# Hybrid layer: attention heads and gated delta rule, with gated output

A Trainium2 kernel in Tile, and a series of changes to it. Each change is traced through the code, then its result is given.

The kernel projects 1024 tokens with matmuls on split high and low fp32r parts, runs eight attention heads and four gated delta-rule heads, then normalizes, gates and projects the result in eight blocks of 128 tokens. Each phase after the setup and the q projection is a Python generator, and `interleave` steps the ready generator of lowest priority number while `Model` simulates the engines. PE instructions stay in traced order; for V, A, G and S the model picks an order by readiness and priority, and `add_manual_dep` chains each engine's instructions in it. In the model a write waits for the recorded users of its reused slot and until the first operation of the tag's previous tile has begun. Intermediates pass through DRAM tiles such as `qk_s`, `gate_s` and `og_s`, and Tile supplies the semaphores.

## The inputs

The reference program's inputs, by name, type and shape:

~~~text
x: float32 [1, 1024, 1024]
norm1_w: float32 [1, 1024]
w_in: float32 [1, 1024, 4104]
sb_norm_w: float32 [1, 64]
gdn_conv_w: float32 [1, 4, 1536]
gdn_A_log: float32 [1, 4]
gdn_dt_bias: float32 [1, 4]
gdn_norm_w: float32 [1, 128]
w_out: float32 [1, 1024, 1024]
final_norm_w: float32 [1024]
~~~

## The kernel

This version passes the check below. Parts that the changes do not touch are left out, as marked.

~~~python
import heapq
from contextlib import ExitStack
import numpy as np
import concourse.bass as bass
import concourse.tile as tile
from concourse import mybir
from concourse.masks import make_identity
F32 = mybir.dt.float32
F32R = mybir.dt.float32r
I32 = mybir.dt.int32
AF = mybir.ActivationFunctionType
ALU = mybir.AluOpType
AX = mybir.AxisListType
MARK = None
P = 128
T = 1024
D = 1024
NB = T // P
NK = D // P
SBH = 8
SBD = 64
GH = 4
EPS = 1e-6
ORDER = "v0 v1 G0 k0 G1 G2 k1 G3 z0 k2 z1 z2 k3 z3 z4 z5 z6 z7".split()
XRB = 8
AP0 = 10
NWIN = 4
WARM = 7
RSB = 4
NSV = 0
DV = 0
AB = 2
LAG = 1
GQ = 100
KQ = 100
G0Q = 1
TK = 6
PACT = 1
HOP = 130
HOPX = 190
HOPP = 200
VG, VA, VF, VO = 0, 10, 20, 15
def _rsqrt(V, pool, y, a, n, tag):
    u = pool.tile([P, n], F32, tag=tag, name=tag) if pool else tag
    V.tensor_scalar(y.bitcast(I32), a.bitcast(I32), -0.5, float(0x5F3759DF), ALU.mult, ALU.add)
    for _ in range(3):
        V.scalar_tensor_tensor(u, y, -0.5, y, ALU.mult, ALU.mult)
        V.tensor_tensor(u, u, a, ALU.mult)
        r = V.scalar_tensor_tensor(y, u, 1.5, y, ALU.add, ALU.mult)
    return r
# ... lines 51 to 56 left out
class Op:
    def __init__(self, eng, ins, cost, prio, seq, table):
        self.eng, self.ins, self.cost, self.prio, self.seq, self.table = eng, ins, cost, prio, seq, table
        self.waits, self.ready, self.end, self.users, self.followers, self.begun = 0, 0.0, None, [], [], False
class Region:
    def __init__(self, shape, space, before):
        self.free = int(np.prod(shape[1:]))
        self.space = space
        n = 1 if space == bass.MemoryType.PSUM else 4 * self.free if space == "SB" else -(-self.free * shape[0] // 16)
        self.writer = np.full(n, -1, np.int64)
        self.mark = np.zeros(n, bool)
        self.reads, self.ops, self.before, self.prev = [], [], before, None
# ... lines 69 to 84 left out
    def idle(self, now):
        return all(o.end is not None and o.end <= now for o in self.ops)
class Pool:
    def __init__(self, ck, pool, space="SB", before=()):
        self.ck, self.pool, self.space, self.before = ck, pool, space, list(before)
        self.slots, self.all, self.last = {}, [], {}
    def tile(self, shape, dtype, name, tag=None, bufs=1):
        if tag is None:
            t = self.pool.tile(shape, dtype, name=name)
        else:
            t = self.pool.tile(shape, dtype, tag=tag, bufs=bufs, name=name)
        key = tag or name
        slots = self.slots.setdefault(key, [])
        before = list(self.before)
        if len(slots) == bufs:
            old = next((r for r in slots if r.idle(self.ck.now)), slots[0])
            slots.remove(old)
            before += old.ops
        r = Region(shape, self.space, before)
        r.prev = self.last.get(key)
        self.last[key] = r
        slots.append(r)
        self.all.append(r)
        self.ck.regions[t.tensor.name] = r
        return t
    def room(self, tag, bufs):
        slots = self.slots.get(tag, ())
        return len(slots) < bufs or any(r.idle(self.ck.now) for r in slots)
    def ops(self):
        return [o for r in self.all for o in r.ops]
class Model:
    def __init__(self, nc, engines):
        self.nc = nc
        self.now, self.events, self.seq = 0.0, [], 0
        self.regions = {}
        self.heads = {e: [] for e in "VAGS"}
        self.busy = {e: False for e in "VAGS"}
        self.order = {e: [] for e in "VAGS"}
        self.pe, self.pe_busy, self.table, self.dma = [], False, None, 0.0
        self.prio, self.label = 0, ""
        for e, real in engines.items():
            setattr(self, e, Recorder(self, e, real))
    def at(self, t, f, *args):
        self.seq += 1
        heapq.heappush(self.events, (t, self.seq, f, args))
# ... lines 130 to 133 left out
    def record(self, eng, ins, outs, inputs, cost, table):
# ... lines 135 to 137 left out
        for ap in outs + inputs:
# ... lines 139 to 145 left out
            if any(ap is o for o in outs):
                r.mark[ids] = True
                keep = []
                for o, rids in r.reads:
                    if o.end is not None and o.end + 500 < self.now:
                        continue
                    if r.mark[rids].any():
                        deps[id(o)] = o
                    keep.append((o, rids))
                r.reads = keep
                r.mark[ids] = False
                r.writer[ids] = len(r.ops)
                for o in r.before:
                    deps[id(o)] = o
                if r.prev and r.prev.ops:
                    first = r.prev.ops[0]
                    if first.begun:
                        r.prev = None
                    else:
                        first.followers.append(op)
                        op.waits += 1
                if r.before and all(o.end is not None and o.end + 500 < self.now for o in r.before):
                    r.before = []
            else:
                if r.space == bass.MemoryType.PSUM:
                    for o, _ in r.reads:
                        if o.eng != eng:
                            deps[id(o)] = o
                r.reads.append((op, ids))
            r.ops.append(op)
        for d in deps.values():
            if d is op or (d.eng == "P" and eng == "P"):
                continue
            if d.end is None:
                d.users.append(op)
                op.waits += 1
            else:
                op.ready = max(op.ready, d.end + self.hop(d, op))
        if eng == "P":
            self.pe.append(op)
            self.pull()
        elif not op.waits:
            self.at(max(self.now, op.ready), self.arrive, op)
        return op
    def hop(self, d, op):
        return HOPP if op.eng == "P" else HOP if d.eng == op.eng else HOPX
    def begin(self, op):
        op.begun = True
        for u in op.followers:
            self.wake(u, self.now)
    def wake(self, u, t):
        u.waits -= 1
        u.ready = max(u.ready, t)
        if not u.waits:
            if u.eng != "P":
                self.at(max(self.now, u.ready), self.arrive, u)
            elif u is self.pe[0]:
                self.pull()
    def finish(self, op):
        op.end = self.now
        for u in op.users:
            self.wake(u, op.end + self.hop(op, u))
        self.at(op.end + HOPP, lambda: None)
    def arrive(self, op):
        heapq.heappush(self.heads[op.eng], (op.prio, op.seq, op))
        if not self.busy[op.eng]:
            self.start(op.eng)
    def start(self, eng):
        if not self.heads[eng]:
            return
        op = heapq.heappop(self.heads[eng])[2]
        self.busy[eng] = True
        self.order[eng].append(op)
# ... lines 219 to 229 left out
    def done(self, op):
# ... lines 231 to 233 left out
        self.start(op.eng)
    def pull(self):
        if self.pe and not self.pe_busy and not self.pe[0].waits:
            self.pe_busy = True
            self.begin(self.pe[0])
            self.at(max(self.now, self.pe[0].ready) + self.pe[0].cost, self.pe_done)
# ... lines 240 to 244 left out
class Recorder:
    def __init__(self, model, eng, real):
        self.model, self.eng, self.real = model, eng, real
    def __getattr__(self, name):
# ... lines 249 to 261 left out
        return call
def cost(eng, name, args, kw):
    size = lambda ap: int(np.prod(ap.shape[1:]))
    n = size(args[0])
# ... lines 266 to 283 left out
class Stream:
    def __init__(self, gen, prio, other):
        self.gen, self.prio, self.other = gen, prio, other
        self.waits, self.gate = [], None
    def ready(self, ck):
        if self.gate and not self.gate():
            return False
        return all(o.end is not None and o.end + HOPP <= ck.now for o in self.waits)
def interleave(ck, room, streams):
    while streams:
        now = []
        if not ck.pe:
            free = room()
            now = [s for s in streams if (free or s.prio >= 100) and s.ready(ck)]
        if not now:
            if not ck.events:
                raise RuntimeError("streams wait for each other")
            ck.advance()
            continue
        s = min(now, key=lambda q: q.prio)
        s.gate, s.waits = None, []
        ck.prio = s.other
        try:
            r = next(s.gen)
        except StopIteration:
            streams.remove(s)
            continue
        if callable(r):
            s.gate = r
        elif isinstance(r, Stream):
            streams.append(r)
        elif r is not None:
            s.waits = r if isinstance(r, list) else [r]
    while ck.events:
        ck.advance()
def block(tc, xT_d, x_d, n1_d, wE_d, wQ_d, wC_d, conv_d, alog_d, dtb_d, mixw_d, wo_d, fnw_d, out_d):
    nc = tc.nc
    ck = Model(nc, {"V": nc.vector, "A": nc.scalar, "G": nc.gpsimd, "P": nc.tensor, "S": nc.sync})
    V, A, G, TE, S = ck.V, ck.A, ck.G, ck.P, ck.S
    def mark(label, d=""):
        ck.label = label
    with ExitStack() as top:
        top.enter_context(tc.manual_schedule(engines={mybir.EngineType.PE}))
        def open_pool(name, space="SB", ctx=top, before=(), **kw):
            if space != "SB":
                kw["space"] = getattr(bass.MemoryType, space)
            return Pool(ck, ctx.enter_context(tc.tile_pool(name=name, bufs=1, **kw)), space, before)
# ... lines 331 to 333 left out
        def pst(tag, bufs):
            return ps.tile([P, 512], F32, tag=tag, bufs=bufs, name=tag)
# ... lines 336 to 339 left out
        ident = cst.tile([P, P], F32, name="ident")
        make_identity(nc, ident)
        one = cst.tile([P, 1], F32, name="one")
        V.memset(one, 1.0)
        n1 = cst.tile([P, NK], F32, name="n1")
        conv = cst.tile([P, 12, 4], F32, name="conv")
        mixw = cst.tile([P, NK], F32, name="mixw")
        alog = cst.tile([P, GH], F32, name="alog")
        dtb = cst.tile([P, GH], F32, name="dtb")
        x0 = cst.tile([P, 4, 16], F32, name="x0")
        low = cst.tile([P, 1], F32, name="low")
        rstd = cst.tile([P, NB], F32, name="rstd")
        rs8 = cst.tile([P, NB], F32, name="rs8")
        rbc = cst.tile([P, T], F32, name="rbc")
        rsg = cst.tile([P, GH, NB], F32, name="rsg")
        gsc = {n: cst.tile([P, GH, NB], F32, name=n) for n in ("beta", "cum", "eg", "neg", "egl", "kd")}
        qk_s = dr.tile([8, 2, P, T], F32R, name="qk_s")
        v_s = dr.tile([NB, P, SBH, 2, SBD], F32R, name="v_s")
        gate_s = dr.tile([NK, P, T], F32, name="gate_s")
        o_s = dr.tile([NB, P, 512], F32, name="o_s")
        og_s = dr.tile([NB, P, GH, P], F32, name="og_s")
        cum_s = dr.tile([2, GH, NB, P], F32, name="cum_s")
        dt_s = dr.tile([GH, 2, P, 4, P], F32, name="dt_s")
        xd0 = dr.tile([16, 16], F32, name="xd0")
        xds = [dr.tile([16 * 1024 + 528], F32, name=f"xd{i}") for i in range(2)]
# ... lines 365 to 368 left out
        xh = px.tile([P, NK, T], F32R, name="xh")
        xl = px.tile([P, NK, T], F32R, name="xl")
# ... lines 371 to 373 left out
        class Columns:
            def __init__(self, e):
                self.e, self.raw, self.hl = e, [], []
            def load(self):
                for u in range(2):
                    r = pr.tile([P, 512], F32, tag="wer", bufs=2, name="wer")
                    S.dma_start(r, wE_d[self.e, :, u * 512:u * 512 + 512])
                    self.raw.append(r)
            def split(self):
                r = self.raw[len(self.hl)]
                h = pr.tile([P, 4, P], F32R, tag="weh", bufs=3, name="weh")
                l = pr.tile([P, 4, P], F32R, tag="wel", bufs=3, name="wel")
                hf = h.rearrange("p k e -> p (k e)")
                on_v = len(nsplit) < NSV
                nsplit.append(h)
                A.activation(hf, r, AF.Copy)
                (V if on_v else G).tensor_tensor(l.rearrange("p k e -> p (k e)"), r, hf.bitcast(F32), ALU.subtract)
                self.hl.append((h, l))
        def mm3(out, lh, ll, rh, rl, start, stop):
            TE.matmul(out, lh, rh, start=start, stop=False)
            TE.matmul(out, lh, rl, start=False, stop=False)
            TE.matmul(out, ll, rh, start=False, stop=stop)
        def q_evac(pt, i, half):
            t = s0.tile([P, 2, 512], F32, tag="xr", bufs=XRB, name="xq")
            hi, lo = t[:, 0, :], t[:, 1, :]
            A.activation(hi.bitcast(F32R), pt, AF.Copy)
            V.tensor_tensor(lo.bitcast(F32R), pt, hi, ALU.subtract)
            S.dma_start(qk_s[i, :, :, half * 512:(half + 1) * 512].rearrange("a p t -> p a t").bitcast(F32), t)
        mark("q")
        chl = []
        for tag, bufs in (("kh", 1), ("kl", 1), ("q2", 1), ("v2a", 2), ("v2a", 2), ("cc", 2), ("cc", 2), ("sg3", 1)):
            chl.append(at_.tile([P, 2, 520], F32R, tag=tag, bufs=bufs, name="chl"))
        sm = at_.tile([P, 768], F32, tag="sg2", name="sm")
# ... lines 407 to 413 left out
        for k in range(NK):
            w = s0.tile([P, 512], F32, tag="wcr", bufs=3, name="wq")
            wh = s0.tile([P, 512], F32R, tag="wqh", bufs=2, name="wqh")
            wl = s0.tile([P, 512], F32R, tag="wql", bufs=2, name="wql")
            xr = s0.tile([P, T], F32, tag="xr", bufs=XRB, name="xr")
# ... lines 419 to 435 left out
        for b in range(NB):
            xr = s0.tile([P, T], F32, tag="xr", bufs=XRB, name="xr")
            S.dma_start(xr, x_d[b * P:(b + 1) * P, :])
            A.activation(xr, xr, AF.Square, accum_out=ssx[:, b:b + 1])
            wc = s0.tile([P, 520], F32, tag="wcr", bufs=3, name="wcr")
# ... lines 441 to 451 left out
        def v_evac(pt, b, col, h0):
            src = pt[:, col:col + 256].rearrange("p (h d) -> p h d", d=SBD)
            v2 = at_.tile([P, 4, 2, SBD], F32R, tag=("al", "ah")[b % 2], bufs=AB, name="v2e")
            A.activation(v2[:, :, 0, :], src, AF.Copy, scale=rstd[:, b:b + 1])
            V.scalar_tensor_tensor(v2[:, :, 1, :], src, rstd[:, b:b + 1], v2[:, :, 0, :].bitcast(F32), ALU.mult, ALU.subtract)
            S.dma_start(v_s[b, :, h0:h0 + 4, :, :].bitcast(F32), v2.bitcast(F32))
        V.memset(ones, 1.0)
        G.affine_select(triu, ones, pattern=[[1, P]], compare_op=ALU.is_ge, fill=0.0, base=0, channel_multiplier=-1)
        def row_scale():
            dgs = []
            for g in range(4):
                if g % 2 == 0:
                    rp = pz()
                dg = at_.tile([P, 2, P], F32, tag="o2", bufs=2, name="dg")
                V.tensor_tensor(dg, ident.unsqueeze(1).to_broadcast([P, 2, P]),
                                rstd[:, 2 * g:2 * g + 2].unsqueeze(2).to_broadcast([P, 2, P]), ALU.mult)
                gs = slice(256 * (g % 2), 256 * (g % 2) + 256)
                TE.matmul(rp[:, gs], ones, dg.rearrange("p b t -> p (b t)"), start=True, stop=True)
                if g % 2:
                    V.tensor_copy(rbc[:, 256 * g - 256:256 * g + 256], rp)
                yield
                mark("rs")
        S.dma_start(xd0, ident[0:16, 0:16])
        S.dma_start(x0.rearrange("p r i -> p (r i)"),
                    xd0.rearrange("(g r) i -> g (r i)", g=4).unsqueeze(0).to_broadcast([32, 4, 64]))
        V.tensor_reduce(low, ident.rearrange("p (q u i) -> p q u i", u=2, i=16)[:, :, 1, :], AX.XY, ALU.add)
        V.memset(zero, 0.0)
        for t in xds:
# ... lines 480 to 483 left out
        xinv = [gd.tile([P, 4, P], F32, name=f"xinv{i}") for i in range(2)]
        w64 = gd.tile([64, 4, 64], F32, name="w64")
        xs = gd.tile([P, 4, 32], F32, name="xs")
# ... lines 487 to 491 left out
        def values(part):
            cs = slice(264 * part, 264 + 256 * part)
            n = 264 - 8 * part
            for b in range(NB):
                if part == 0 and b == RSB:
                    yield from row_scale()
                yield lambda: ps.room("pp", 2)
                mark(f"v{part}")
                bs = slice(b * P, (b + 1) * P)
                pt = pp()
                for k in range(NK):
                    mm3(pt[:, 0:n], xh[:, k, bs], xl[:, k, bs], chl[k][:, 0, cs], chl[k][:, 1, cs], k == 0, k == NK - 1)
                    if k % 2 and k < NK - 1:
                        yield
                        mark(f"v{part}")
                if part == 0:
                    V.tensor_scalar(ga[:, b, :], pt[:, 0:8], rstd[:, b:b + 1], None, ALU.mult)
                v_evac(pt, b, 8 - 8 * part, 4 * part)
                yield
            flags[f"v{part}"] = True
            if part == 1:
                yield lambda: "dec" in flags
                flags["sp"] = True
        def decays():
            mark("dec")
            n32 = GH * NB
            V.tensor_tensor(xg, ga[:, :, 4:8].rearrange("p c h -> p h c"), dtb.unsqueeze(2).to_broadcast([P, GH, NB]), ALU.add)
            V.scalar_tensor_tensor(ab, xg, -1.0, xg, ALU.mult, ALU.max)
            A.activation(ug, ab, AF.Exp, scale=-1.0)
            A.activation(ea, alog, AF.Exp)
            V.tensor_scalar(y1, ug, 2.0, None, ALU.add)
            V.reciprocal(y1, y1)
            V.tensor_tensor(y1, y1, ug, ALU.mult)
            V.tensor_tensor(y2, y1, y1, ALU.mult)
            V.tensor_scalar(hn, y2, 1.0 / 17.0, 1.0 / 15.0, ALU.mult, ALU.add)
            for c in (13.0, 11.0, 9.0, 7.0, 5.0, 3.0, 1.0):
                V.tensor_tensor(hn, hn, y2, ALU.mult)
                V.tensor_scalar(hn, hn, 1.0 / c, None, ALU.add)
            V.tensor_tensor(hn, hn, y1, ALU.mult)
            V.tensor_scalar(xg, xg, 0.0, None, ALU.max)
            V.scalar_tensor_tensor(hn, hn, 2.0, xg, ALU.mult, ALU.add)
            r = V.scalar_tensor_tensor(hn, hn, -1.0, ea.unsqueeze(2).to_broadcast([P, GH, NB]), ALU.mult, ALU.mult)
            hf = hn.rearrange("p h c -> p (h c)")
            yield r
            mark("dec")
            gp = pz()
            TE.matmul(gp[:, 0:n32], triu, hf, start=True, stop=True)
            TE.matmul(gp[:, n32:2 * n32], ones, hf, start=True, stop=True)
            cum = gsc["cum"]
            fl = lambda t: t.rearrange("p h c -> p (h c)")
            V.tensor_copy(fl(cum), gp[:, 0:n32])
            V.tensor_copy(gl, gp[:, n32:2 * n32])
            A.activation(fl(gsc["eg"]), fl(cum), AF.Exp)
            A.activation(fl(gsc["egl"]), gl, AF.Exp)
            V.tensor_tensor(gl, gl, fl(cum), ALU.subtract)
            V.tensor_scalar(gl, gl, 0.0, None, ALU.min)
            A.activation(fl(gsc["kd"]), gl, AF.Exp)
            yield V.tensor_scalar(gsc["neg"], gsc["eg"], -1.0, None, ALU.mult)
            mark("dec")
            ct = pz()
            TE.transpose(ct[0:n32, 0:P], fl(cum), ident)
            TE.transpose(ct[0:n32, P:2 * P], fl(gsc["eg"]), ident)
            cs = at_.tile([P, 2 * P], F32, tag="al", bufs=AB, name="cs")
            V.tensor_copy(cs[0:n32], ct[0:n32, 0:2 * P])
            S.dma_start(cum_s.rearrange("a h c j -> (h c) a j"), cs[0:n32].rearrange("p (a j) -> p a j", a=2))
            yield
            mark("dec")
            for h in range(GH):
                for g in range(2):
                    hc = slice(4 * g, 4 * g + 4)
                    cb = gd.tile([P, 4, P], F32, tag="kn", bufs=3, name="cb")
                    S.dma_start(cb, cum_s[0, h, hc].partition_broadcast(P))
                    dt = gd.tile([P, 4, P], F32, tag="dt", bufs=2, name="dt")
                    (V if DV else G).tensor_tensor(dt, cb, cum[:, h, hc].unsqueeze(2).to_broadcast([P, 4, P]), ALU.subtract)
                    G.affine_select(dt, dt, pattern=[[0, 4], [1, P]], compare_op=ALU.is_ge, fill=-1e4, base=0, channel_multiplier=-1)
                    A.activation(dt, dt, AF.Exp)
                    S.dma_start(dt_s[h, g], dt)
                    yield
                    mark("dec")
            A.activation(gsc["beta"], ga[:, :, 0:4].rearrange("p c h -> p h c"), AF.Sigmoid)
            flags["dec"] = True
        def k_evac(i):
            def evac(pt, half):
                hs = slice(half * 512, (half + 1) * 512)
                lo = pr.tile([P, 512], F32R, tag="kt", bufs=2, name="kt")
                kt = lo.bitcast(F32)
                V.tensor_tensor(kt, pt, rbc[:, hs], ALU.mult)
                hi = pr.tile([P, 512], F32R, tag="sqh", bufs=1, name="sqh")
                A.activation(hi, kt, AF.Copy)
                G.tensor_tensor(lo, kt, hi.bitcast(F32), ALU.subtract)
                S.dma_start(qk_s[4 + i, 0, :, hs].bitcast(F32), hi.bitcast(F32))
                return S.dma_start(qk_s[4 + i, 1, :, hs].bitcast(F32), lo.bitcast(F32))
            return evac
        def z_evac(i):
            def evac(pt, half):
                hs = slice(half * 512, (half + 1) * 512)
                zt = pr.tile([P, 512], F32, tag="kt", bufs=2, name="zt")
                V.tensor_tensor(zt, pt, rbc[:, hs], ALU.mult)
                zs = pr.tile([P, 512], F32, tag="sqh", bufs=1, name="zs")
                A.activation(zs, zt, AF.Sigmoid)
                G.tensor_tensor(zt, zt, zs, ALU.mult)
                return S.dma_start(gate_s[i, :, hs], zt)
            return evac
        def g_evac(h, kind):
            if kind == 1:
                gst[h] = dict(kq=[])
            if kind == 2:
                gst[h]["vt"] = gd.tile([P, NB, P], F32, tag="vt", name="vt")
            wv = conv[:, 4 * kind + h, :]
            last = []
            def evac(pt, half):
                pre = gd.tile([P, 515], F32, tag="pre", bufs=2, name="pre")
                if half == 0:
                    G.memset(pre[:, 0:3], 0.0)
                else:
                    V.tensor_copy(pre[:, 0:3], last[0][:, 512:515])
                last.append(pre)
                V.tensor_tensor(pre[:, 3:515], pt, rbc[:, half * 512:(half + 1) * 512], ALU.mult)
                ac = gd.tile([P, 512], F32, tag="ac", name="ac")
                A.activation(ac, pre[:, 0:512], AF.Copy, scale=wv[:, 0:1])
                for i in range(1, 4):
                    V.scalar_tensor_tensor(ac, pre[:, i:i + 512], wv[:, i:i + 1], ac, ALU.mult, ALU.add)
                sg = pre[:, 0:512]
                A.activation(sg, ac, AF.Sigmoid)
                if kind == 1:
                    gst[h]["kq"].append(gd.tile([P, 4, 2, P], F32, tag="kq", bufs=5, name="kq"))
                if kind == 2:
                    dst = gst[h]["vt"][:, 4 * half:4 * half + 4, :]
                else:
                    dst = gst[h]["kq"][half][:, :, 1 - kind, :]
                return G.tensor_tensor(dst, ac.rearrange("p (c t) -> p c t", c=4),
                                       sg.rearrange("p (c t) -> p c t", c=4), ALU.mult)
            return evac
        def projections():
# ... lines 626 to 632 left out
            def take():
                for n, (name, ok) in enumerate(todo):
                    if ok():
                        del todo[n]
                        if name[0] == "v":
                            return name, None
                        e = {"k": 0, "z": 16}.get(name[0])
                        e = 4 + 4 * int(name[2]) + int(name[1]) if name[0] == "G" else e + int(name[1])
                        cols = Columns(e)
                        cols.load()
                        return name, cols
                return None
            def split(nxt, n):
                while nxt and nxt[1] and len(nxt[1].hl) < n:
                    nxt[1].split()
            nxt = take()
            split(nxt, 2)
            while nxt:
                name, cols = nxt
                if name[0] == "v":
                    nxt = take()
                    split(nxt, 2)
                    yield from values(int(name[1]))
                    continue
                fill.prio = {"G": GQ if int(name[1]) > G0Q else 100, "k": KQ}.get(name[0], 100)
                mark(name)
                for half in range(2):
                    hs = slice(half * 512, (half + 1) * 512)
                    yield lambda: ps.room("pp", 2)
                    mark(name)
                    pt = pp()
                    for k in range(NK):
                        n = 8 * half + k
                        if n == TK:
                            nxt = take()
                        if n == TK + 5:
                            split(nxt, 1)
                        if n == 12:
                            split(nxt, 2)
                        h, l = cols.hl[k // 4]
                        mm3(pt, h[:, k % 4, :], l[:, k % 4, :], xh[:, k, hs], xl[:, k, hs], k == 0, k == NK - 1)
                        if k < NK - 1:
                            yield
                            mark(name)
                    if half == 0:
                        if name[0] == "G":
                            ev = g_evac(int(name[1]), int(name[2]))
                        else:
                            ev = {"k": k_evac, "z": z_evac}[name[0]](int(name[1]))
                    if half and name[0] == "G" and name[1] > "1":
                        yield lambda: f"c{2 * int(name[1]) - 4}" in flags
                        mark(name)
                    flags[name if half else name + ".0"] = ev(pt, half)
                    yield
                    mark(name)
# ... lines 688 to 696 left out
            yield flags[name]
        def delta_pre():
            yield lambda: "v0" in flags
            yield from decays()
            for h in range(GH):
                for g in range(2):
                    u = 2 * h + g
                    yield from until(f"G{h}2" if g else f"G{h}2.0")
                    yield lambda: (u < 2 or f"i{u - 2}" in flags) and (u < 3 or f"c{u - 3}" in flags)
                    yield from gdn_pre(h, g)
        def delta_solve(g):
            for h in range(GH):
                u = 2 * h + g
                yield from until(f"p{u}")
                yield from gdn_inv(h, g)
                flags[f"i{u}"] = True
        def delta_scan():
            for h in range(GH):
                for g in range(2):
                    u = 2 * h + g
                    yield lambda: f"i{u}" in flags
                    yield from until(f"q{u}")
                    yield from gdn_chain(h, g)
                    flags[f"c{u}"] = True
            flags["g"] = True
        def gdn_pre(h, g):
# ... lines 723 to 725 left out
            kn = gd.tile([P, 4, P], F32, tag="kn", bufs=3, name="kn")
            ss = gd.tile([P, 2, 4], F32, tag="ss", name="ss")
            cb = gd.tile([P, 4, P], F32, tag="cb", name="cb")
            S.dma_start(cb, cum_s[1, h, cs].partition_broadcast(P))
            dt = gd.tile([P, 4, P], F32, tag="dt", bufs=2, name="dt")
            S.dma_start(dt, dt_s[h, g])
            mark(f"gp{h}")
            for which in range(2):
# ... lines 734 to 737 left out
                for j in range(4):
                    jk = gd.tile([P, P], F32, tag="gjk", name="gjk")
# ... lines 740 to 746 left out
            rr = gd.tile([P, 2, 4], F32, tag="rr", bufs=3, name="rr")
            _rsqrt(V, gd, rr.rearrange("p a c -> p (a c)"), ss.rearrange("p a c -> p (a c)"), 8, "rru")
            r2b = gd.tile([P, 4], F32, tag="r2b", bufs=3, name="r2b")
            V.tensor_tensor(r2b, rr[:, 0, :], rr[:, 0, :], ALU.mult)
            V.tensor_tensor(r2b, r2b, gsc["beta"][:, h, cs], ALU.mult)
            mr2b = gd.tile([P, 4], F32, tag="mr2b", name="mr2b")
            r = V.tensor_scalar(mr2b, r2b, -1.0, None, ALU.mult)
            nk = gd.tile([P, 4], F32, tag="nk", name="nk")
            V.tensor_tensor(nk, ss[:, 0, :], rr[:, 0, :], ALU.mult)
            r2k = gd.tile([P, 4], F32, tag="r2k", bufs=3, name="r2k")
            V.tensor_tensor(r2k, r2b, gsc["kd"][:, h, cs], ALU.mult)
            yield r
            nkv = gd.tile([P, 4, P], F32, tag="nkv", bufs=3, name="nkv")
            nm = dt
            at = gd.tile([P, 4, P], F32, tag="at", bufs=3, name="at")
# ... lines 762 to 785 left out
        def gdn_inv(h, g):
# ... lines 787 to 789 left out
            X, W = xinv[g], w64
            bd = dr.tile([16, 32, 32], F32, tag="bd", bufs=2, name="bd")
# ... lines 792 to 795 left out
            br = gd.tile([P, 16, 32], F32, tag="br", name="br")
# ... lines 797 to 802 left out
            for i in range(1, 16):
                tm = gd.tile([P, 4, 16], F32, tag="tm", name="tm")
# ... lines 805 to 810 left out
            xc = gd.tile([P, 4, 32], F32, tag="xc", bufs=2, name="xc")
# ... lines 812 to 815 left out
            wc = gd.tile([P, 4, 32], F32, tag="wc", bufs=2, name="wc")
# ... lines 817 to 824 left out
            yt = gd.tile([P, 4, 32], F32, tag="yt", name="yt")
# ... lines 826 to 851 left out
            y1 = gd.tile([P, 4, 32], F32, tag="yt", name="y1")
# ... lines 853 to 875 left out
            y2 = gd.tile([P, 4, 64], F32, tag="yt", name="y2")
# ... lines 877 to 885 left out
        def gdn_chain(h, g):
# ... lines 887 to 889 left out
            X = xinv[g]
            sso = gd.tile([P, 4], F32, tag="sso", name="sso")
            s_prev = gst[h].get("state")
            pend = []
            for j in range(4):
# ... lines 895 to 900 left out
                else:
                    TE.matmul(ks, kq[:, j, 0, :], s_prev, start=True, stop=True)
                    xc = gd.tile([P, P], F32, tag="xct", bufs=2, name="xct")
# ... lines 904 to 906 left out
                vr = gd.tile([P, P], F32, tag="vr", bufs=2, name="vr")
                r = None
                if c < NB - 1:
                    v2 = gd.tile([P, P], F32, tag="v2", bufs=2, name="v2")
# ... lines 911 to 914 left out
                if c < NB - 1:
                    ds = pz()[:, 0:P]
                    TE.matmul(ds, kn[:, j, :], v2, start=True, stop=True)
                    s_new = gd.tile([P, P], F32, tag="state", bufs=3, name="state")
                    if c == 0:
                        t_s = V.tensor_copy(s_new, ds)
                    else:
                        t_s = V.scalar_tensor_tensor(s_new, s_prev, gsc["egl"][:, h, c:c + 1], ds, ALU.mult, ALU.add)
                    yield
                if pend:
                    yield pend.pop()()
                def out(c=c, j=j, s_in=s_prev, vr=vr):
                    mark(f"gc{h}")
                    ob = pz()[:, 0:P]
                    if c > 0:
                        TE.matmul(ob, kq[:, j, 1, :], s_in, start=True, stop=False)
                    TE.matmul(ob, at[:, j, :], vr, start=(c == 0), stop=True)
                    oe = gd.tile([P, P], F32, tag="goe", bufs=2, name="goe")
                    A.activation(oe, ob, AF.Copy)
                    S.dma_start(og_s[c, :, h, :], oe)
                    jk = gd.tile([P, P], F32, tag="gjk", name="gjk")
                    A.activation(jk, ob, AF.Square, accum_out=sso[:, j:j + 1])
                    return t_s
# ... lines 938 to 944 left out
            t0 = gd.tile([P, 4], F32, tag="t0", name="t0")
# ... lines 946 to 952 left out
        def attention():
            yield lambda: "sp" in flags
            for i in range(2):
                ccs.append(at_.tile([P, T + 1], F32, tag="cc", bufs=2, name="cc"))
                V.memset(ccs[i][:, T:T + 1], 1.0)
            for h in range(SBH):
                yield lambda: f"k{h // 2}" in flags
                mark(f"a{h}")
                kh = at_.tile([P, T], F32R, tag="kh", name="kh")
                kl = at_.tile([P, T], F32R, tag="kl", name="kl")
                q2 = at_.tile([P, T], F32R, tag="q2", name="q2")
                v2 = at_.tile([P, NB, P], F32R, tag="v2a", bufs=2, name="v2a")
                i, r = h // 2, slice((h % 2) * 64, (h % 2) * 64 + 64)
                loads = [S.dma_start(q2.bitcast(F32), qk_s[i, :, r, :].bitcast(F32))]
                for n, t in enumerate((kh, kl)):
                    loads.append(S.dma_start(t.bitcast(F32), qk_s[4 + i, n, r, :].unsqueeze(0).to_broadcast([2, SBD, T]).bitcast(F32)))
                S.dma_start(v2.bitcast(F32), v_s[:, :, h].rearrange("b s u d -> s b (u d)").bitcast(F32))
                hd[h] = (q2, kh, kl, v2)
                yield loads
                for w in range(4):
                    tok = f"w{w}"
                    yield lambda: busy[tok] == 0 and len([1 for v in busy if v[0] == "w" and busy[v]]) < NWIN
                    busy[tok] = 1
                    yield Stream(window(h, w, tok), AP0 + 0.01 * (4 * h + w), VA + 0.01 * (4 * h + w))
                    yield lambda: f"s{h}{w}" in flags
            yield lambda: f"e{SBH - 1}3" in flags
        def window(h, w, tok):
            q2, kh, kl, v2 = hd[h]
            sg2 = at_.tile([P, 2, 256 * (w + 1)], F32, tag=f"sg{w}", name="sg")
# ... lines 982 to 1012 left out
            for j in range(w + 1 + LAG):
                if j <= w:
# ... lines 1015 to 1022 left out
                    ah = at_.tile([P, 512], F32R, tag="ah", bufs=AB, name="ah")
                    al = at_.tile([P, 512], F32R, tag="al", bufs=AB, name="al")
# ... lines 1025 to 1048 left out
            o2 = at_.tile([P, 256], F32, tag="o2", bufs=2, name="o2")
# ... lines 1050 to 1055 left out
            oe = at_.tile([P, 2, SBD], F32, tag="oe", bufs=2, name="oe")
# ... lines 1057 to 1061 left out
        def wo_raw(k):
            pool, tag, bufs = ((pools[0], "wor", 1), (pools[0], "xr", 1), (pools[0], "mh", 1), (pools[0], "ml", 1),
                               (at_, "v2a", 2), (at_, "kh", 1), (pools.get(1), "y", 2), (pools.get(1), "y", 2))[k]
            r = pool.tile([P, D], F32, tag=tag, bufs=bufs, name="wor")
            S.dma_start(r, wo_d[k * P:(k + 1) * P, :])
            wts[k] = r
        def wo_split(k):
            w, pool = wts[k], pools[k // 4]
            wh, wl = [pool.tile([P, D], F32R, name=f"wo{n}{k}") for n in "hl"]
            A.activation(wh, w, AF.Copy, scale=mixw[:, k:k + 1])
            wts[k] = (wh, wl, V.scalar_tensor_tensor(wl, w, mixw[:, k:k + 1], wh.bitcast(F32), ALU.mult, ALU.subtract))
        def out_weights():
            yield lambda: "g" in flags
            mark("wo")
            gdn_ctx.close()
            pools[0] = open_pool("f0", before=gd.ops())
            flags["pool0"] = True
            yield lambda: "l0" in flags or f"e{SBH - 1}0" not in flags or "z3" not in flags
            mark("wo")
            for k in range(4):
                wo_raw(k)
            for k in range(4):
                mark("wo")
                wo_split(k)
            flags["wo"] = True
            yield lambda: f"s{SBH - 1}3" in flags
            mark("wo")
            for k in (4, 5):
                wo_raw(k)
            yield lambda: "proj" in flags
            mark("wo")
            proj_ctx.close()
            pools[1] = open_pool("f1", before=px.ops(), side="right")
            for k in (6, 7):
                wo_raw(k)
            fnw = wts["fnw"] = pools[1].tile([P, D], F32, name="fnw")
            S.dma_start(fnw, fnw_d.partition_broadcast(P))
            flags["fnw"] = True
            for k in range(4, NK):
                wo_split(k)
            flags["wo2"] = True
        ready = {}
        def mixed():
            fi = None
            for b in range(NB):
                yield lambda: f"e{SBH - 1}{b // 2}" in flags and "pool0" in flags and "z3" in flags and (b < 2 or f"m{b - 2}" in flags)
                mark(f"f{b}")
                fi = pools[0]
                mx = fi.tile([P, D], F32, tag="mx", bufs=2, name="mx")
                S.dma_start(mx[:, 0:512], o_s[b])
                gt = fi.tile([P, NK, P], F32, tag="gt", bufs=2, name="gt")
                bs = slice(b * P, (b + 1) * P)
                S.dma_start(gt[:, 0:4, :], gate_s[0:4, :, bs].rearrange("k e t -> e k t"))
                S.dma_start(mx[:, 512:D], og_s[b].rearrange("p h d -> p (h d)"))
                flags[f"l{b}"] = True
                o = mx[:, 0:512].rearrange("p (h d) -> p h d", d=SBD)
                sq = fi.tile([P, 512], F32, tag="sq", name="sq")
                G.tensor_tensor(sq, mx[:, 0:512], mx[:, 0:512], ALU.mult)
                ss = fi.tile([P, SBH], F32, tag="ssb", name="ssb")
                V.tensor_reduce(ss, sq.rearrange("p (h d) -> p h d", d=SBD), AX.X, ALU.add)
                V.tensor_scalar(ss, ss, 1.0 / SBD, EPS, ALU.mult, ALU.add)
                rs = fi.tile([P, SBH], F32, tag="rsb", name="rsb")
                _rsqrt(V, fi, rs, ss, SBH, "rsu")
                r = V.tensor_tensor(o, o, rs.unsqueeze(2).to_broadcast([P, SBH, SBD]), ALU.mult)
                for g in range(GH):
                    gs = slice(512 + g * P, 512 + (g + 1) * P)
                    V.tensor_scalar(mx[:, gs], mx[:, gs], rsg[:, g, b:b + 1], None, ALU.mult)
                ready["mx", b] = (mx, gt)
                flags[f"mx{b}"] = r
        def prepare():
            for b in range(NB):
                yield from until(f"mx{b}")
                yield lambda: (b < 2 or f"f{b - 2}" in flags) and ("fnw" if b else "wo") in flags
                mark(f"f{b}")
                mx, gt = ready["mx", b]
                bs = slice(b * P, (b + 1) * P)
                fi = pools[b % 2]
                xr = fi.tile([P, D], F32, tag="xr", name="xr")
                S.dma_start(xr, x_d[bs, :])
                mh = fi.tile([P, NK, P], F32R, tag="mh", name="mh")
                ml = fi.tile([P, NK, P], F32R, tag="ml", name="ml")
                for g in range(2):
                    if g == (b == 0):
                        yield lambda: ("z7" if b >= 4 else "z7.0") in flags
                        mark(f"f{b}")
                        r = S.dma_start(gt[:, 4:8, :], gate_s[4:8, :, bs].rearrange("k e t -> e k t"))
                        if g:
                            yield r
                    mark(f"f{b}")
                    tp = pz()
                    for j in range(4):
                        k = 4 * g + j
                        TE.transpose(tp[:, j * P:(j + 1) * P], mx[:, k * P:(k + 1) * P], ident)
                    gv, hv, lv = [t[:, 4 * g:4 * g + 4, :].rearrange("p k t -> p (k t)") for t in (gt, mh, ml)]
                    fv = pools[0].tile([P, 512], F32, tag="mf", bufs=2, name="mf")
                    V.tensor_tensor(fv, tp, gv, ALU.mult)
                    A.activation(hv, fv, AF.Copy)
                    t_m = G.tensor_tensor(lv, fv, hv.bitcast(F32), ALU.subtract)
                    if g or b == 0:
                        ready[b, g] = (mh, ml, xr, t_m)
                    yield
                flags[f"m{b}"] = True
        def product():
            for b in range(NB):
# ... lines 1166 to 1175 left out
                y = pools[1].tile([P, D], F32, tag="y", bufs=2, name="y")
                sy = pools[1].tile([P, 3], F32, tag="sy", bufs=2, name="sy")
# ... lines 1178 to 1201 left out
                ry = pools[1].tile([P, 1], F32, tag="ry", bufs=2, name="ry")
# ... lines 1203 to 1215 left out
                    S.dma_start(out_d[os_, :], y)
                flags[f"f{b}"] = True
        fill = Stream(projections(), 100, VF)
        interleave(ck, lambda: ps.room("pz", 4),
                   [Stream(delta_scan(), 0, VG), Stream(delta_solve(0), 0.5, VG + 0.5), Stream(delta_solve(1), 0.51, VG + 0.51),
                    Stream(delta_pre(), 0.7, VG + 0.7), Stream(attention(), AP0 - 0.005, VA), Stream(out_weights(), 48, VO), fill,
                    Stream(mixed(), 49, VO), Stream(prepare(), 50, VG), Stream(product(), 101, VG)])
        order = mybir.DependencyInfo(mybir.DependencyClass.NoSync, mybir.DependencyReason.DATA)
        for ops in ck.order.values():
            for a, b in zip(ops, ops[1:]):
                tc.add_manual_dep(b.ins, a.ins.name, order, reason="order")
def kernel(x, norm1_w, w_in, sb_norm_w, gdn_conv_w, gdn_A_log, gdn_dt_bias, gdn_norm_w, w_out, final_norm_w):
# ... lines 1228 to 1232 left out
    args = [nc.dram_tensor(n, a.shape, mybir.dt.from_np(a.dtype), kind="ExternalInput").ap() for n, a in arrays.items()]
    args.append(nc.dram_tensor("out", (T, D), F32, kind="ExternalOutput").ap())
# ... lines 1235 to 1254 left out
~~~

## The check

Each version is built for the chip and then run in the instruction-level simulator with its race detector on. The run must end, and the outputs must be finite and agree with the reference within bounds. A version can fail by a data race (a PSUM bank conflict among them), a semaphore race, a deadlock, NaN or inf, wrong values, a read of memory that it has not written, or a refusal by the build. The simulator fills memory that was never written with NaN and refuses most reads of bytes that still belong to an earlier tile. Tile gives a tile its slot at its first write; tiles of one tag take their slots in the order in which the code first writes them, while other ready work may be reordered; a deadlock over slots is found when the kernel is built.

## Change 1, to the kernel above

~~~diff
--- before.py
+++ after.py
@@ -40,6 +40,7 @@
 HOPX = 190
 HOPP = 200
 VG, VA, VF, VO = 0, 10, 20, 15
+VD, VS, ZP = 25, 5, 9
 def _rsqrt(V, pool, y, a, n, tag):
     u = pool.tile([P, n], F32, tag=tag, name=tag) if pool else tag
     V.tensor_scalar(y.bitcast(I32), a.bitcast(I32), -0.5, float(0x5F3759DF), ALU.mult, ALU.add)
@@ -380,6 +381,7 @@
                     S.dma_start(r, wE_d[self.e, :, u * 512:u * 512 + 512])
                     self.raw.append(r)
             def split(self):
+                ck.prio, prio = VS, ck.prio
                 r = self.raw[len(self.hl)]
                 h = pr.tile([P, 4, P], F32R, tag="weh", bufs=3, name="weh")
                 l = pr.tile([P, 4, P], F32R, tag="wel", bufs=3, name="wel")
@@ -389,6 +391,7 @@
                 A.activation(hf, r, AF.Copy)
                 (V if on_v else G).tensor_tensor(l.rearrange("p k e -> p (k e)"), r, hf.bitcast(F32), ALU.subtract)
                 self.hl.append((h, l))
+                ck.prio = prio
         def mm3(out, lh, ll, rh, rl, start, stop):
             TE.matmul(out, lh, rh, start=start, stop=False)
             TE.matmul(out, lh, rl, start=False, stop=False)
@@ -457,20 +460,16 @@
             S.dma_start(v_s[b, :, h0:h0 + 4, :, :].bitcast(F32), v2.bitcast(F32))
         V.memset(ones, 1.0)
         G.affine_select(triu, ones, pattern=[[1, P]], compare_op=ALU.is_ge, fill=0.0, base=0, channel_multiplier=-1)
-        def row_scale():
-            dgs = []
-            for g in range(4):
-                if g % 2 == 0:
-                    rp = pz()
-                dg = at_.tile([P, 2, P], F32, tag="o2", bufs=2, name="dg")
-                V.tensor_tensor(dg, ident.unsqueeze(1).to_broadcast([P, 2, P]),
-                                rstd[:, 2 * g:2 * g + 2].unsqueeze(2).to_broadcast([P, 2, P]), ALU.mult)
-                gs = slice(256 * (g % 2), 256 * (g % 2) + 256)
-                TE.matmul(rp[:, gs], ones, dg.rearrange("p b t -> p (b t)"), start=True, stop=True)
-                if g % 2:
-                    V.tensor_copy(rbc[:, 256 * g - 256:256 * g + 256], rp)
-                yield
-                mark("rs")
+        def diagonal(g):
+            dg = at_.tile([P, 2, P], F32, tag="o2", bufs=2, name="dg")
+            V.tensor_tensor(dg, ident.unsqueeze(1).to_broadcast([P, 2, P]),
+                            rstd[:, 2 * g:2 * g + 2].unsqueeze(2).to_broadcast([P, 2, P]), ALU.mult)
+            return dg
+        def row_scale(half, dgs):
+            rp = pz()
+            for g, dg in enumerate(dgs):
+                TE.matmul(rp[:, 256 * g:256 * g + 256], ones, dg.rearrange("p b t -> p (b t)"), start=True, stop=True)
+            V.tensor_copy(rbc[:, 512 * half:512 * half + 512], rp)
         S.dma_start(xd0, ident[0:16, 0:16])
         S.dma_start(x0.rearrange("p r i -> p (r i)"),
                     xd0.rearrange("(g r) i -> g (r i)", g=4).unsqueeze(0).to_broadcast([32, 4, 64]))
@@ -493,8 +492,12 @@
             cs = slice(264 * part, 264 + 256 * part)
             n = 264 - 8 * part
             for b in range(NB):
-                if part == 0 and b == RSB:
-                    yield from row_scale()
+                if part == 0 and b >= RSB:
+                    mark("rs")
+                    if RSB < b < RSB + 3:
+                        row_scale(b - RSB - 1, dgs)
+                    if b < RSB + 2:
+                        dgs = [diagonal(2 * (b - RSB) + g) for g in range(2)]
                 yield lambda: ps.room("pp", 2)
                 mark(f"v{part}")
                 bs = slice(b * P, (b + 1) * P)
@@ -512,7 +515,7 @@
             if part == 1:
                 yield lambda: "dec" in flags
                 flags["sp"] = True
-        def decays():
+        def decays(me):
             mark("dec")
             n32 = GH * NB
             V.tensor_tensor(xg, ga[:, :, 4:8].rearrange("p c h -> p h c"), dtb.unsqueeze(2).to_broadcast([P, GH, NB]), ALU.add)
@@ -654,7 +657,7 @@
                     split(nxt, 2)
                     yield from values(int(name[1]))
                     continue
-                fill.prio = {"G": GQ if int(name[1]) > G0Q else 100, "k": KQ}.get(name[0], 100)
+                fill.prio = {"G": GQ if int(name[1]) > G0Q else 100, "k": KQ, "z": 100 if int(name[1]) < ZP else 9}.get(name[0], 100)
                 mark(name)
                 for half in range(2):
                     hs = slice(half * 512, (half + 1) * 512)
@@ -697,7 +700,7 @@
             yield flags[name]
         def delta_pre():
             yield lambda: "v0" in flags
-            yield from decays()
+            yield from decays(pre)
             for h in range(GH):
                 for g in range(2):
                     u = 2 * h + g
@@ -920,7 +923,7 @@
                         t_s = V.tensor_copy(s_new, ds)
                     else:
                         t_s = V.scalar_tensor_tensor(s_new, s_prev, gsc["egl"][:, h, c:c + 1], ds, ALU.mult, ALU.add)
-                    yield
+                    yield None if pend else t_s
                 if pend:
                     yield pend.pop()()
                 def out(c=c, j=j, s_in=s_prev, vr=vr):
@@ -1216,9 +1219,10 @@
                     S.dma_start(out_d[os_, :], y)
                 flags[f"f{b}"] = True
         fill = Stream(projections(), 100, VF)
+        pre = Stream(delta_pre(), 0.7, VG + 0.7)
         interleave(ck, lambda: ps.room("pz", 4),
                    [Stream(delta_scan(), 0, VG), Stream(delta_solve(0), 0.5, VG + 0.5), Stream(delta_solve(1), 0.51, VG + 0.51),
-                    Stream(delta_pre(), 0.7, VG + 0.7), Stream(attention(), AP0 - 0.005, VA), Stream(out_weights(), 48, VO), fill,
+                    pre, Stream(attention(), AP0 - 0.005, VA), Stream(out_weights(), 48, VO), fill,
                     Stream(mixed(), 49, VO), Stream(prepare(), 50, VG), Stream(product(), 101, VG)])
         order = mybir.DependencyInfo(mybir.DependencyClass.NoSync, mybir.DependencyReason.DATA)
         for ops in ck.order.values():
~~~

The change gives weight splits their own priority, splits `row_scale` into `diagonal` and a per-half `row_scale` run between blocks of `values`, and lets `gdn_chain` wait on `t_s` when `pend` is empty. Two things are to be checked: whether both halves of `rbc` are filled from the right `dg` tiles before any evacuation reads them, and whether `weh` and `wel` tiles are first written in code order.

`RSB` is 4. Block 4 of `values(0)` writes `diagonal(0)` and `diagonal(1)`; block 5 calls `row_scale(0, dgs)` on them and then writes `diagonal(2)` and `diagonal(3)`; block 6 calls `row_scale(1, dgs)`. Each `dg` gives 256 columns, so the calls fill `rbc[:, 0:512]` and `rbc[:, 512:1024]`. Tag `o2` has two slots, and the first pair's matmuls are issued before the second pair exists. Both matmuls of a half use `start=True` in one bank; the Trainium skill's PSUM page says this clears written bits, not data, so the left 256 columns survive. The first readers of `rbc` are the evacuations of `G0`, two names after `v0` in `ORDER`.

With `NSV` at 0, A first-writes every `weh` and G every `wel`, all at priority 5. In `record`, `first.followers.append(op)` holds each write until the previous tile's first operation has begun, so `ck.order` keeps code order, and `ck.prio = prio` restores the caller's value.

In `gdn_chain`, both branches above the yield set `t_s` from operations already recorded, so that wait ends.

Verdict: it passes the check.

Result: the version passed the check.

## Change 2, on top of change 1

~~~diff
--- before.py
+++ after.py
@@ -40,7 +40,7 @@
 HOPX = 190
 HOPP = 200
 VG, VA, VF, VO = 0, 10, 20, 15
-VD, VS, ZP = 25, 5, 9
+VD, VS, ZP, TS = 25, -1, 14, 9
 def _rsqrt(V, pool, y, a, n, tag):
     u = pool.tile([P, n], F32, tag=tag, name=tag) if pool else tag
     V.tensor_scalar(y.bitcast(I32), a.bitcast(I32), -0.5, float(0x5F3759DF), ALU.mult, ALU.add)
@@ -376,10 +376,12 @@
             def __init__(self, e):
                 self.e, self.raw, self.hl = e, [], []
             def load(self):
+                ck.prio, prio = VS, ck.prio
                 for u in range(2):
                     r = pr.tile([P, 512], F32, tag="wer", bufs=2, name="wer")
                     S.dma_start(r, wE_d[self.e, :, u * 512:u * 512 + 512])
                     self.raw.append(r)
+                ck.prio = prio
             def split(self):
                 ck.prio, prio = VS, ck.prio
                 r = self.raw[len(self.hl)]
@@ -559,6 +561,7 @@
             S.dma_start(cum_s.rearrange("a h c j -> (h c) a j"), cs[0:n32].rearrange("p (a j) -> p a j", a=2))
             yield
             mark("dec")
+            me.other = VD
             for h in range(GH):
                 for g in range(2):
                     hc = slice(4 * g, 4 * g + 4)
@@ -572,6 +575,7 @@
                     yield
                     mark("dec")
             A.activation(gsc["beta"], ga[:, :, 0:4].rearrange("p c h -> p h c"), AF.Sigmoid)
+            me.other = VG + 0.7
             flags["dec"] = True
         def k_evac(i):
             def evac(pt, half):
@@ -585,6 +589,7 @@
                 S.dma_start(qk_s[4 + i, 0, :, hs].bitcast(F32), hi.bitcast(F32))
                 return S.dma_start(qk_s[4 + i, 1, :, hs].bitcast(F32), lo.bitcast(F32))
             return evac
+        gate7 = []
         def z_evac(i):
             def evac(pt, half):
                 hs = slice(half * 512, (half + 1) * 512)
@@ -592,7 +597,10 @@
                 V.tensor_tensor(zt, pt, rbc[:, hs], ALU.mult)
                 zs = pr.tile([P, 512], F32, tag="sqh", bufs=1, name="zs")
                 A.activation(zs, zt, AF.Sigmoid)
-                G.tensor_tensor(zt, zt, zs, ALU.mult)
+                r = G.tensor_tensor(zt, zt, zs, ALU.mult)
+                if i == NK - 1:
+                    gate7.append(zt)
+                    return r
                 return S.dma_start(gate_s[i, :, hs], zt)
             return evac
         def g_evac(h, kind):
@@ -657,7 +665,7 @@
                     split(nxt, 2)
                     yield from values(int(name[1]))
                     continue
-                fill.prio = {"G": GQ if int(name[1]) > G0Q else 100, "k": KQ, "z": 100 if int(name[1]) < ZP else 9}.get(name[0], 100)
+                fill.prio = {"G": GQ if int(name[1]) > G0Q else 100, "k": KQ, "z": 100 if 2 * int(name[1]) < ZP else 9}.get(name[0], 100)
                 mark(name)
                 for half in range(2):
                     hs = slice(half * 512, (half + 1) * 512)
@@ -668,7 +676,7 @@
                         n = 8 * half + k
                         if n == TK:
                             nxt = take()
-                        if n == TK + 5:
+                        if n == TS:
                             split(nxt, 1)
                         if n == 12:
                             split(nxt, 2)
@@ -678,6 +686,8 @@
                             yield
                             mark(name)
                     if half == 0:
+                        if name[0] == "z" and 2 * int(name[1]) + 1 >= ZP:
+                            fill.prio = 9
                         if name[0] == "G":
                             ev = g_evac(int(name[1]), int(name[2]))
                         else:
@@ -1145,11 +1155,13 @@
                 ml = fi.tile([P, NK, P], F32R, tag="ml", name="ml")
                 for g in range(2):
                     if g == (b == 0):
-                        yield lambda: ("z7" if b >= 4 else "z7.0") in flags
+                        yield lambda: "z6" in flags
                         mark(f"f{b}")
-                        r = S.dma_start(gt[:, 4:8, :], gate_s[4:8, :, bs].rearrange("k e t -> e k t"))
+                        r = S.dma_start(gt[:, 4:7, :], gate_s[4:7, :, bs].rearrange("k e t -> e k t"))
                         if g:
                             yield r
+                    if g:
+                        yield lambda: ("z7" if b >= 4 else "z7.0") in flags
                     mark(f"f{b}")
                     tp = pz()
                     for j in range(4):
@@ -1157,7 +1169,11 @@
                         TE.transpose(tp[:, j * P:(j + 1) * P], mx[:, k * P:(k + 1) * P], ident)
                     gv, hv, lv = [t[:, 4 * g:4 * g + 4, :].rearrange("p k t -> p (k t)") for t in (gt, mh, ml)]
                     fv = pools[0].tile([P, 512], F32, tag="mf", bufs=2, name="mf")
-                    V.tensor_tensor(fv, tp, gv, ALU.mult)
+                    if g:
+                        V.tensor_tensor(fv[:, 0:384], tp[:, 0:384], gv[:, 0:384], ALU.mult)
+                        V.tensor_tensor(fv[:, 384:512], tp[:, 384:512], gate7[b // 4][:, (b % 4) * P:(b % 4) * P + P], ALU.mult)
+                    else:
+                        V.tensor_tensor(fv, tp, gv, ALU.mult)
                     A.activation(hv, fv, AF.Copy)
                     t_m = G.tensor_tensor(lv, fv, hv.bitcast(F32), ALU.subtract)
                     if g or b == 0:
~~~

The change keeps the last gate's `zt` tiles in `gate7` instead of storing them to `gate_s`, and alters priorities of weight loads, splits, `decays` and late projections. Two things are to be checked: whether the `kt` slots and their pool stay held until `prepare` has read `gate7` for all blocks, and whether tiles of `wer`, `kn` and `dt` are first written in code order under the new priorities.

`z7` ends `ORDER`, so its two `zt` tiles are the last of tag `kt` and keep both slots. Block `b` reads its own token columns of `gate7[b // 4]`, and the reuse recorded after `proj_ctx.close()` is that of `px`. In `record` each write waits until `r.prev.ops[0]` has begun, so `wer`, `kn` and `dt` keep code order whatever `VS` and `VD` are.

That rule looks only at the previous tile. For `g` of 1, `fv` now has two V writes: columns 0:384 need `gv`, columns 384:512 need `gate7`. From block 1 on, the `gt[:, 4:7, :]` load is not waited for. Behind the 512 KiB `xr` load it lands about 3.7 µs on (the Trainium skill's DMA page: 2 µs plus bytes at 436 GB/s), while the eight transposes read data already on chip. V starts columns 384:512 first, and `add_manual_dep` chains 0:384 behind them.

Both multiplies read one bank of `tp`, and Tile serializes such a same-bank pair within a tensor in traced order, 0:384 first, so each multiply waits for the other. Block 1's `gt` is never released, block 2's holds the second slot behind the stuck V order, and block 3's `gt[:, 0:4, :]` load gets none: a deadlock.

Verdict: it deadlocks.

Result: the version deadlocked.

~~~text
DeadlockException: Deadlock detected!
Tile gt_7956 (needed by I-7957, InstDMACopy from kernel.py::254) is waiting for a slot of tag 'gt' (without tag= or offset=, a tile's tag is its name) of pool 'f0' (bufs=2); all of that tag's slots are held by gt_7504, gt_7905.
If the tiles on a line above must be live at the same time, raise bufs= for their tag or give some of them another tag.
  line 1255, in kernel: with tile.TileContext(nc) as tc:
~~~

## Change 3, on top of change 1

~~~diff
--- before.py
+++ after.py
@@ -40,7 +40,7 @@
 HOPX = 190
 HOPP = 200
 VG, VA, VF, VO = 0, 10, 20, 15
-VD, VS, ZP = 25, 5, 9
+VD, VS, ZP = 25, -1, 18
 def _rsqrt(V, pool, y, a, n, tag):
     u = pool.tile([P, n], F32, tag=tag, name=tag) if pool else tag
     V.tensor_scalar(y.bitcast(I32), a.bitcast(I32), -0.5, float(0x5F3759DF), ALU.mult, ALU.add)
@@ -559,6 +559,7 @@
             S.dma_start(cum_s.rearrange("a h c j -> (h c) a j"), cs[0:n32].rearrange("p (a j) -> p a j", a=2))
             yield
             mark("dec")
+            me.other = VD
             for h in range(GH):
                 for g in range(2):
                     hc = slice(4 * g, 4 * g + 4)
@@ -572,6 +573,7 @@
                     yield
                     mark("dec")
             A.activation(gsc["beta"], ga[:, :, 0:4].rearrange("p c h -> p h c"), AF.Sigmoid)
+            me.other = VG + 0.7
             flags["dec"] = True
         def k_evac(i):
             def evac(pt, half):
@@ -585,6 +587,7 @@
                 S.dma_start(qk_s[4 + i, 0, :, hs].bitcast(F32), hi.bitcast(F32))
                 return S.dma_start(qk_s[4 + i, 1, :, hs].bitcast(F32), lo.bitcast(F32))
             return evac
+        gate7 = []
         def z_evac(i):
             def evac(pt, half):
                 hs = slice(half * 512, (half + 1) * 512)
@@ -592,7 +595,10 @@
                 V.tensor_tensor(zt, pt, rbc[:, hs], ALU.mult)
                 zs = pr.tile([P, 512], F32, tag="sqh", bufs=1, name="zs")
                 A.activation(zs, zt, AF.Sigmoid)
-                G.tensor_tensor(zt, zt, zs, ALU.mult)
+                r = G.tensor_tensor(zt, zt, zs, ALU.mult)
+                if i == NK - 1:
+                    gate7.append(zt)
+                    return r
                 return S.dma_start(gate_s[i, :, hs], zt)
             return evac
         def g_evac(h, kind):
@@ -657,7 +663,7 @@
                     split(nxt, 2)
                     yield from values(int(name[1]))
                     continue
-                fill.prio = {"G": GQ if int(name[1]) > G0Q else 100, "k": KQ, "z": 100 if int(name[1]) < ZP else 9}.get(name[0], 100)
+                fill.prio = {"G": GQ if int(name[1]) > G0Q else 100, "k": KQ, "z": 100 if 2 * int(name[1]) < ZP else 9}.get(name[0], 100)
                 mark(name)
                 for half in range(2):
                     hs = slice(half * 512, (half + 1) * 512)
@@ -678,6 +684,8 @@
                             yield
                             mark(name)
                     if half == 0:
+                        if name[0] == "z" and 2 * int(name[1]) + 1 >= ZP:
+                            fill.prio = 9
                         if name[0] == "G":
                             ev = g_evac(int(name[1]), int(name[2]))
                         else:
@@ -1145,11 +1153,13 @@
                 ml = fi.tile([P, NK, P], F32R, tag="ml", name="ml")
                 for g in range(2):
                     if g == (b == 0):
-                        yield lambda: ("z7" if b >= 4 else "z7.0") in flags
+                        yield lambda: "z6" in flags
                         mark(f"f{b}")
-                        r = S.dma_start(gt[:, 4:8, :], gate_s[4:8, :, bs].rearrange("k e t -> e k t"))
+                        r = S.dma_start(gt[:, 4:7, :], gate_s[4:7, :, bs].rearrange("k e t -> e k t"))
                         if g:
                             yield r
+                    if g:
+                        yield lambda: ("z7" if b >= 4 else "z7.0") in flags
                     mark(f"f{b}")
                     tp = pz()
                     for j in range(4):
@@ -1157,7 +1167,11 @@
                         TE.transpose(tp[:, j * P:(j + 1) * P], mx[:, k * P:(k + 1) * P], ident)
                     gv, hv, lv = [t[:, 4 * g:4 * g + 4, :].rearrange("p k t -> p (k t)") for t in (gt, mh, ml)]
                     fv = pools[0].tile([P, 512], F32, tag="mf", bufs=2, name="mf")
-                    V.tensor_tensor(fv, tp, gv, ALU.mult)
+                    if g:
+                        V.tensor_tensor(fv[:, 0:384], tp[:, 0:384], gv[:, 0:384], ALU.mult)
+                        V.tensor_tensor(fv[:, 384:512], tp[:, 384:512], gate7[b // 4][:, (b % 4) * P:(b % 4) * P + P], ALU.mult)
+                    else:
+                        V.tensor_tensor(fv, tp, gv, ALU.mult)
                     A.activation(hv, fv, AF.Copy)
                     t_m = G.tensor_tensor(lv, fv, hv.bitcast(F32), ALU.subtract)
                     if g or b == 0:
~~~

The change keeps the last gate's `zt` tiles on chip in `gate7` for `prepare`, raises split priority, and runs the decay loop at `VD`. Two things are to be checked: whether `kn` and `dt` tiles of `decays` and `gdn_pre` are first written in code order across the switch of `me.other`, and whether the `kt` tiles in `gate7` stay allocated until the last block's multiply reads them.

`decays` and `gdn_pre` run one after the other inside the single stream `pre`. `interleave` copies `s.other` into `ck.prio` at each step, so `me.other` alters only the heap key. A `kn` or `dt` write still carries a wait on the first operation of the tag's previous tile, so code order holds across the switch.

Tag `kt` has two slots. `z7` is last in `ORDER`, its two halves fill `gate7`, and no later `kt` tile asks for a slot.

What decides is the order of the two multiplies into `fv` in `prepare`. For `g` of 1 its first write in the code, columns 0:384, reads `gv`; the second, 384:512, reads `gate7`. Block 0 yields on its gate load; block 1 does not, so its first multiply waits for `gt[:, 4:7, :]` from DRAM, queued after `xr`, while the second needs only the transposes and a finished on-chip tile. `r.prev` orders neither against the other. V takes 384:512 first and `add_manual_dep` puts 0:384 behind it, yet both read one bank of `tp`, and Tile serializes such a same-bank pair within a tensor in traced order, 0:384 first.

V stops there. Block 1's `gt` is never released, block 2's `gt` has the other slot, and block 3's first `gt` load waits forever.

Verdict: it deadlocks.

Result: the version deadlocked.

~~~text
DeadlockException: Deadlock detected!
Tile gt_7956 (needed by I-7957, InstDMACopy from kernel.py::254) is waiting for a slot of tag 'gt' (without tag= or offset=, a tile's tag is its name) of pool 'f0' (bufs=2); all of that tag's slots are held by gt_7536, gt_7849.
If the tiles on a line above must be live at the same time, raise bufs= for their tag or give some of them another tag.
  line 1253, in kernel: with tile.TileContext(nc) as tc:
~~~
